# Staged weight preparation for the first-half Winograd gate/up units, with a later switch-over from the plain units and adjusted pacing

A Trainium2 kernel in Tile, reviewed for correctness before it was run.

## The reference

~~~python
import jax, jax.numpy as jnp
from jax import lax
import numpy as np
D_MODEL = 1024
BATCH = 1
SEQ = 1024
DEPTH = 1
DEC_BATCH = 1
DEC_SEQ = 32
PAST_LEN = 256
CHUNK = 64
HEAD_DIM = 64
H_MLSTM = 4
H_FOX = 8
G_GMLP = 4
D_MLSTM = H_MLSTM * HEAD_DIM
D_FOX = H_FOX * HEAD_DIM
D_GMLP = G_GMLP * HEAD_DIM
D_MIX = D_MLSTM + D_FOX + D_GMLP
MLP_CHUNK = 128
Q_BLOCK = 128
D_FF = ((8 * D_MODEL + 3 * 256 - 1) // (3 * 256)) * 256
IN_SIZES = (D_MLSTM, D_MLSTM, D_MLSTM, D_MLSTM, H_MLSTM, H_MLSTM, D_FOX, D_FOX, D_FOX, H_FOX, D_GMLP, D_GMLP)
N_IN = 4 * D_MLSTM + 2 * H_MLSTM + 3 * D_FOX + H_FOX + 2 * D_GMLP
ALPHA = (2 * DEPTH) ** 0.25
BETA = (8 * DEPTH) ** -0.25
LN_EPS = 1e-5
HN_EPS = 1e-6
FOX_SCALE = HEAD_DIM ** -0.5
kernel_name = "hybrid_mlstm_fox_gmlp_stream_step"
def _layer_norm(x, g, b):
    xf = x.astype(jnp.float32)
    mu = xf.mean(-1, keepdims=True)
    var = jnp.square(xf - mu).mean(-1, keepdims=True)
    return ((xf - mu) * lax.rsqrt(var + LN_EPS) * g + b).astype(x.dtype)
def _head_norm(h):
    mu = h.mean(-1, keepdims=True)
    var = jnp.square(h - mu).mean(-1, keepdims=True)
    return (h - mu) * lax.rsqrt(var + HN_EPS)
def _mlstm_chunk(carry, inp):
    C0, n0, m0 = carry
    q, k, v, li, lf = inp
    L = q.shape[1]
    bT = jnp.cumsum(lf, axis=1).transpose(0, 2, 1)
    liT = li.transpose(0, 2, 1)
    causal = jnp.tril(jnp.ones((L, L), bool))
    dmat = jnp.where(causal, bT[..., :, None] - bT[..., None, :] + liT[..., None, :], -jnp.inf)
    inter = m0[..., None] + bT
    m = jnp.maximum(inter, dmat.max(-1))
    w_intra = jnp.exp(dmat - m[..., None])
    w_inter = jnp.exp(inter - m)
    s = jnp.einsum('bthd,bshd->bhts', q, k) * w_intra
    num = (jnp.einsum('bhts,bshd->bthd', s, v)
           + jnp.einsum('bthk,bhkv->bthv', q, C0) * w_inter.transpose(0, 2, 1)[..., None])
    den = s.sum(-1) + jnp.einsum('bthk,bhk->bht', q, n0) * w_inter
    den = jnp.maximum(jnp.abs(den), jnp.exp(-m))
    h = num / den.transpose(0, 2, 1)[..., None]
    m_end = m[..., -1]
    w_end = jnp.exp(dmat[..., -1, :] - m_end[..., None])
    d0 = jnp.exp(inter[..., -1] - m_end)
    C1 = d0[..., None, None] * C0 + jnp.einsum('bhs,bshk,bshv->bhkv', w_end, k, v)
    n1 = d0[..., None] * n0 + jnp.einsum('bhs,bshk->bhk', w_end, k)
    return (C1, n1, m_end), h
def _mlstm(q, k, v, li, lf, state0, blk):
    B, S = q.shape[:2]
    nc = S // blk
    def to_blocks(a):
        return a.reshape(B, nc, blk, *a.shape[2:]).swapaxes(0, 1)
    final, h = lax.scan(_mlstm_chunk, state0,
                        (to_blocks(q), to_blocks(k), to_blocks(v), to_blocks(li), to_blocks(lf)))
    return h.swapaxes(0, 1).reshape(B, S, H_MLSTM, HEAD_DIM), final
def _fox_prompt(q, k, v, logf):
    B, S = q.shape[:2]
    nb = S // Q_BLOCK
    Ft = jnp.cumsum(logf, axis=1).transpose(0, 2, 1)
    qb = q.reshape(B, nb, Q_BLOCK, H_FOX, HEAD_DIM).swapaxes(0, 1)
    Fb = Ft.reshape(B, H_FOX, nb, Q_BLOCK).transpose(2, 0, 1, 3)
    pos_k = jnp.arange(S)
    def block(args):
        i, qi, Fi = args
        pos_q = i * Q_BLOCK + jnp.arange(Q_BLOCK)
        logits = (jnp.einsum('bthd,bshd->bhts', qi, k) * FOX_SCALE
                  + Fi[..., None] - Ft[:, :, None, :])
        logits = jnp.where(pos_k[None, :] <= pos_q[:, None], logits, -jnp.inf)
        p = jax.nn.softmax(logits, axis=-1)
        return jnp.einsum('bhts,bshd->bthd', p, v)
    out = lax.map(block, (jnp.arange(nb), qb, Fb))
    return out.swapaxes(0, 1).reshape(B, S, H_FOX, HEAD_DIM)
def _fox_sample(q, k, v, logf, k_c, v_c, logf_c):
    P, T = k_c.shape[1], q.shape[1]
    k_all = jnp.concatenate([k_c, k], axis=1)
    v_all = jnp.concatenate([v_c, v], axis=1)
    Ft = jnp.cumsum(jnp.concatenate([logf_c, logf], axis=1), axis=1).transpose(0, 2, 1)
    logits = (jnp.einsum('bthd,bshd->bhts', q, k_all) * FOX_SCALE
              + Ft[:, :, P:, None] - Ft[:, :, None, :])
    mask = jnp.arange(P + T)[None, :] <= (P + jnp.arange(T))[:, None]
    p = jax.nn.softmax(jnp.where(mask, logits, -jnp.inf), axis=-1)
    return jnp.einsum('bhts,bshd->bthd', p, v_all)
def _spatial_gate(u, vn, ws, bs):
    B, S, _ = u.shape
    L = min(S, MLP_CHUNK)
    w = jnp.where(jnp.tril(jnp.ones((L, L), bool)), ws[:, :L, :L], 0.0)
    vc = vn.reshape(B, S // L, L, G_GMLP, HEAD_DIM)
    z = jnp.einsum('gts,bnsgc->bntgc', w, vc) + bs[:, :L].T[None, None, :, :, None]
    return u * z.reshape(B, S, D_GMLP).astype(u.dtype)
def _layer(x, c, p, cache):
    (w_ada, b_ada, w_in, b_mlstm_i, b_mlstm_f, mlstm_norm_g, b_fox_f, gmlp_ln_g, gmlp_ln_b,
     gmlp_ws, gmlp_bs, w_o, ln1_g, ln1_b, w_gate, w_up, w_down, ln2_g, ln2_b) = p
    B, S, _ = x.shape
    dt = x.dtype
    f32 = jnp.float32
    mod = jax.nn.silu(c) @ w_ada + b_ada
    sh1, sc1, g1, sh2, sc2, g2 = jnp.split(mod[:, None, :], 6, axis=-1)
    h = x * (1 + sc1) + sh1
    split_at = np.cumsum(IN_SIZES)[:-1].tolist()
    mq, mk, mv, mo, mi, mf, fq, fk, fv, ff, gu, gv = jnp.split(h @ w_in, split_at, axis=-1)
    def heads(a, n):
        return a.reshape(B, S, n, HEAD_DIM).astype(f32)
    li = mi.astype(f32) + b_mlstm_i
    lf = jax.nn.log_sigmoid(mf.astype(f32) + b_mlstm_f)
    if cache is None:
        st0 = (jnp.zeros((B, H_MLSTM, HEAD_DIM, HEAD_DIM), f32),
               jnp.zeros((B, H_MLSTM, HEAD_DIM), f32),
               jnp.full((B, H_MLSTM), -jnp.inf, f32))
        blk = CHUNK
    else:
        st0 = (cache[3].astype(f32), cache[4].astype(f32), cache[5].astype(f32))
        blk = S
    hm, (C1, n1, m1) = _mlstm(heads(mq, H_MLSTM), heads(mk, H_MLSTM) * HEAD_DIM ** -0.5,
                              heads(mv, H_MLSTM), li, lf, st0, blk)
    hm = (_head_norm(hm) * mlstm_norm_g.reshape(H_MLSTM, HEAD_DIM)
          * jax.nn.sigmoid(heads(mo, H_MLSTM)))
    fk_h, fv_h = heads(fk, H_FOX), heads(fv, H_FOX)
    logf = jax.nn.log_sigmoid(ff.astype(f32) + b_fox_f)
    if cache is None:
        hf = _fox_prompt(heads(fq, H_FOX), fk_h, fv_h, logf)
    else:
        hf = _fox_sample(heads(fq, H_FOX), fk_h, fv_h, logf,
                         cache[0].astype(f32), cache[1].astype(f32), cache[2].astype(f32))
    vn = _layer_norm(gv, gmlp_ln_g, gmlp_ln_b)
    hg = _spatial_gate(gu, vn, gmlp_ws, gmlp_bs)
    mix = jnp.concatenate([hm.reshape(B, S, D_MLSTM).astype(dt),
                           hf.reshape(B, S, D_FOX).astype(dt), hg], axis=-1) @ w_o
    x = _layer_norm(ALPHA * x + (1 + g1) * mix, ln1_g, ln1_b)
    h = x * (1 + sc2) + sh2
    y = (jax.nn.silu(h @ w_gate) * (h @ w_up)) @ w_down
    x = _layer_norm(ALPHA * x + (1 + g2) * y, ln2_g, ln2_b)
    new = (fk_h.astype(dt), fv_h.astype(dt), logf.astype(dt),
           C1.astype(dt), n1.astype(dt), m1.astype(dt), vn)
    return x, new
def setup_inputs(seed: int = 0) -> dict:
    key = jax.random.key(seed)
    ks = jax.random.split(key, 40)
    cnt = [0]
    def nk():
        cnt[0] += 1
        return ks[cnt[0] - 1]
    def nrm(shape, s=1.0):
        return s * jax.random.normal(nk(), shape, jnp.float32)
    def uni(shape, lo, hi):
        return jax.random.uniform(nk(), shape, jnp.float32, lo, hi)
    return {
        'x_prompt': nrm((BATCH, SEQ, D_MODEL)),
        'x_sample': nrm((DEC_BATCH, DEC_SEQ, D_MODEL)),
        'cache_fox_k': nrm((DEPTH, DEC_BATCH, PAST_LEN, H_FOX, HEAD_DIM)),
        'cache_fox_v': nrm((DEPTH, DEC_BATCH, PAST_LEN, H_FOX, HEAD_DIM)),
        'cache_fox_logf': jax.nn.log_sigmoid(3.5 + nrm((DEPTH, DEC_BATCH, PAST_LEN, H_FOX))),
        'state_mlstm_C': nrm((DEPTH, DEC_BATCH, H_MLSTM, HEAD_DIM, HEAD_DIM), 0.5),
        'state_mlstm_n': nrm((DEPTH, DEC_BATCH, H_MLSTM, HEAD_DIM), 0.5),
        'state_mlstm_m': nrm((DEPTH, DEC_BATCH, H_MLSTM)),
        'c_prompt': nrm((BATCH, D_MODEL)),
        'c_sample': nrm((DEC_BATCH, D_MODEL)),
        'w_ada': nrm((DEPTH, D_MODEL, 6 * D_MODEL), 0.5 * D_MODEL ** -0.5),
        'b_ada': nrm((DEPTH, 6 * D_MODEL), 0.05),
        'w_in': nrm((DEPTH, D_MODEL, N_IN), D_MODEL ** -0.5),
        'b_mlstm_i': nrm((DEPTH, H_MLSTM), 0.1),
        'b_mlstm_f': uni((DEPTH, H_MLSTM), 3.0, 6.0),
        'mlstm_norm_g': 1.0 + nrm((DEPTH, D_MLSTM), 0.05),
        'b_fox_f': uni((DEPTH, H_FOX), 2.0, 5.0),
        'gmlp_ln_g': 1.0 + nrm((DEPTH, D_GMLP), 0.05),
        'gmlp_ln_b': nrm((DEPTH, D_GMLP), 0.05),
        'gmlp_ws': nrm((DEPTH, G_GMLP, MLP_CHUNK, MLP_CHUNK), MLP_CHUNK ** -0.5),
        'gmlp_bs': 1.0 + nrm((DEPTH, G_GMLP, MLP_CHUNK), 0.1),
        'w_o': nrm((DEPTH, D_MIX, D_MODEL), BETA * D_MIX ** -0.5),
        'ln1_g': 1.0 + nrm((DEPTH, D_MODEL), 0.05),
        'ln1_b': nrm((DEPTH, D_MODEL), 0.05),
        'w_gate': nrm((DEPTH, D_MODEL, D_FF), D_MODEL ** -0.5),
        'w_up': nrm((DEPTH, D_MODEL, D_FF), D_MODEL ** -0.5),
        'w_down': nrm((DEPTH, D_FF, D_MODEL), BETA * D_FF ** -0.5),
        'ln2_g': 1.0 + nrm((DEPTH, D_MODEL), 0.05),
        'ln2_b': nrm((DEPTH, D_MODEL), 0.05),
    }
def reference(x_prompt, x_sample, cache_fox_k, cache_fox_v, cache_fox_logf, state_mlstm_C, state_mlstm_n,
              state_mlstm_m, c_prompt, c_sample, w_ada, b_ada, w_in, b_mlstm_i, b_mlstm_f, mlstm_norm_g,
              b_fox_f, gmlp_ln_g, gmlp_ln_b, gmlp_ws, gmlp_bs, w_o, ln1_g, ln1_b, w_gate, w_up, w_down,
              ln2_g, ln2_b):
    xp, xs = x_prompt, x_sample
    new_p, new_s = [], []
    for l in range(DEPTH):
        p = (w_ada[l], b_ada[l], w_in[l], b_mlstm_i[l], b_mlstm_f[l], mlstm_norm_g[l], b_fox_f[l],
             gmlp_ln_g[l], gmlp_ln_b[l], gmlp_ws[l], gmlp_bs[l], w_o[l], ln1_g[l], ln1_b[l],
             w_gate[l], w_up[l], w_down[l], ln2_g[l], ln2_b[l])
        xp, st_p = _layer(xp, c_prompt, p, None)
        xs, st_s = _layer(xs, c_sample, p, (cache_fox_k[l], cache_fox_v[l], cache_fox_logf[l],
                                             state_mlstm_C[l], state_mlstm_n[l], state_mlstm_m[l]))
        new_p.append(st_p)
        new_s.append(st_s)
    def stk(lst, i):
        return jnp.stack([e[i] for e in lst], axis=0)
    return (xp, xs,
            stk(new_p, 0), stk(new_p, 1), stk(new_p, 2), stk(new_p, 3), stk(new_p, 4), stk(new_p, 5),
            stk(new_s, 0), stk(new_s, 1), stk(new_s, 2), stk(new_s, 3), stk(new_s, 4), stk(new_s, 5),
            stk(new_s, 6))
_drawn_inputs = setup_inputs
def setup_inputs(seed=0):
    import zlib
    import numpy as np
    out = dict(_drawn_inputs(seed))
    spreads = {}
    factors = {'cache_fox_logf': 31.829, 'mlstm_norm_g': 8.0, 'gmlp_bs': 3.118}
    for name, (base, spread) in spreads.items():
        noise = np.random.default_rng([zlib.crc32(name.encode()), seed]).standard_normal(out[name].shape)
        drawn = base * np.exp(spread * noise) if base else spread * noise
        out[name] = __import__('jax').numpy.asarray(drawn.astype(out[name].dtype))
    for name, factor in factors.items():
        out[name] = (out[name] * factor).astype(out[name].dtype)
    return out
~~~

## The kernel before

This version passed the check below.

Parts that the change does not touch are left out, as marked.

~~~python
from contextlib import ExitStack
import concourse.bass as bass
import concourse.tile as tile
from concourse import mybir
from concourse.masks import make_causal_mask, make_identity, make_upper_triangular
F32 = mybir.dt.float32
F32R = mybir.dt.float32r
AF = mybir.ActivationFunctionType
ALU = mybir.AluOpType
AX = mybir.AxisListType
PSUM = bass.MemoryType.PSUM
DRAM = bass.MemoryType.DRAM
P = 128
D = 1024
KT = 8
S = 1024
T = 1056
NS = 32
PAST = 256
GO = (0, 512)
GN = (512, 544)
QD = 2
MM = (((0, 256), (256, 512)), ((0, 272), (272, 544)))
LN = MM
WIDE = ((0, 512),)
GROUPS = ((0, 3), (3, 3), (6, 4), (10, 4), (14, 4), (18, 4))
WOB = 5
UPF = 0
LWE = 1
NB = (3, 2, 2)
PRE = 5
EB = 4
T1 = (0, 0, 0, 2)
XB, AB = (3, 6)
HPA = 200
MLB = (1, 2, 3, 4, 5)
RESE = "pp"
TAFF = ("aaaaaaaa", "aaaaaaav")
ORDER = "q0 f0 g q1 a f1 a g S q2 f2 k1p s a q3 f3 a v q4 f4 a q5 f5 o a m0 G0 q6 f6 a m1 G1p G2p q7 m2 f7 a m3 G3"
FP = (0, 1)
RAW = 3
WAKE = (10, 11)
WB = 3
FF = 22
SJ = 3
S0 = 3
PACE = 1.9
TS = 1
ALPHA = 2.0 ** 0.25
LN_EPS = 1e-5
HN_EPS = 1e-6
NEG = -1e30
def weave(*parts):
    parts = list(parts)
    while parts:
        for p in list(parts):
            if next(p, parts) is parts:
                parts.remove(p)
def f(ap):
    return ap.bitcast(F32)
class Kernel:
    def __init__(self, ctx, tc, d):
        self.ctx, self.tc, self.nc, self.d = ctx, tc, tc.nc, d
        self.n = 0
        self.phase = "start"
    def pool(self, name, bufs=1, ctx=None, **kw):
        if "space" not in kw:
            kw["reuse_waits"] = "tile"
        return (ctx or self.ctx).enter_context(self.tc.tile_pool(name=name, bufs=bufs, **kw))
    def t(self, pool, shape, dt=F32, tag=None, bufs=None):
        self.n += 1
        kw = {} if bufs is None else {"bufs": bufs}
        return pool.tile(shape, dt, tag=tag, name=f"{self.phase}_{tag}_{self.n}", **kw)
    def load(self, out, in_):
        self.lastload = self.nc.sync.dma_start(out, in_)
        return self.lastload
    def store(self, out, in_, eng=None):
        return (eng or self.nc.sync).dma_start(out, in_)
    def traced(self, part):
        n = len(self.nc.cur_bb.bb.instructions)
        next(part)
        return self.nc.cur_bb.bb.instructions[n:]
    def tie(self, ins, target, engines):
        for i in ins:
            if i.engine in engines and "DMA" not in type(i).__name__ and "Dma" not in type(i).__name__:
                self.tc.add_manual_dep(i, target.ins.name, mybir.DependencyInfo(
                    mybir.DependencyClass.NoSync, mybir.DependencyReason.SCHED_ONLY), reason="order")
    def weights(self, src, nk, ncol, eng=None, pool=None):
        nc = self.nc
        pool, width = (pool, 1024) if pool else (self.wp, 1056)
        out = []
        step = min(nk, 1056 // ncol)
        for k0 in range(0, nk, step):
            w = step * ncol
            raw = self.t(self.wp, [P, 1056], F32, "raw", RAW)
            self.load(raw[:, :w], src[:, k0 * ncol:k0 * ncol + w])
            hi = self.t(pool, [P, width], F32R, "whi", WB)
            lo = self.t(pool, [P, width], F32R, "wlo", WB)
            nc.scalar.copy(hi[:, :w], raw[:, :w])
            (eng or nc.vector).tensor_tensor(lo[:, :w], raw[:, :w], f(hi[:, :w]), ALU.subtract)
            self.raws = (self.raws if k0 else []) + [raw[:, k * ncol:(k + 1) * ncol] for k in range(step)]
            for k in range(step):
# ... lines 103 to 112 left out
    def constants(self):
# ... lines 114 to 116 left out
        self.colp = t([P, 92], "colp")
        self.ct = self.t(self.wp, [P, KT, 2], F32, "whi", WB)
        self.load(self.ct, d["cT"])
        self.ones32 = t([P, 32], "ones32")
# ... lines 121 to 145 left out
        self.cs = t([P, KT, 2], "cs")
        e = self.t(self.wp, [P, KT, 2], F32, "wlo", WB)
        nc.scalar.activation(e, self.ct, AF.Exp, scale=-1.0)
        nc.vector.tensor_scalar(e, e, 1.0, None, ALU.add)
# ... lines 150 to 155 left out
    def ada(self, units, pool, tag, bufs, ppool, ptag):
        self.phase = "ada"
        for _ in self.ada_parts(units, [self.ada_load(u, pool, tag, bufs) for u in units], ppool, ptag):
            pass
    def ada_load(self, u, pool, tag, bufs):
        raws = []
# ... lines 162 to 233 left out
    def pinned(self, first, *engines):
        for e in engines:
            chain = [i for i in self.nc.cur_bb.bb.instructions[first:] if i.engine == e]
            for a, b in zip(chain, chain[1:]):
                self.tc.add_manual_dep(b, a.name, mybir.DependencyInfo(
                    mybir.DependencyClass.NoSync, mybir.DependencyReason.SCHED_ONLY), reason="pinned")
    def fm_first(self, src):
        nc = self.nc
        N = 384
# ... lines 243 to 260 left out
        def unit(k):
            ada[k] = self.ada_parts((k,), (araw[k],), self.pt, "t")
            next(ada[k])
        def split(k):
            hi, lo = (self.t(self.wp, [P, 1056], F32R, x, WB)[:, :2 * N] for x in ("whi", "wlo"))
            nc.scalar.copy(hi, raw[k])
# ... lines 267 to 408 left out
    def evac_gv(self, tt, ps, n):
# ... lines 410 to 421 left out
        if tt == 8:
            self.store(self.d["o_vn"], v[:n])
    def evac_qk(self, h, act=False):
        nc = self.nc
        def evac(o, n, ps):
# ... lines 427 to 489 left out
    def gates(self):
# ... lines 491 to 502 left out
        R = 36
# ... lines 504 to 583 left out
        A = scan[1][:, 64:]
        E = small(R, 2)
# ... lines 586 to 589 left out
        EI = small(R, 2, 9)
# ... lines 591 to 632 left out
    def mlstm(self, j):
        self.phase = "mlstm"
        nc, mx = self.nc, self.mx
        L = P if j < 8 else NS
        C = self.C if j < 8 else self.Cs
# ... lines 638 to 877 left out
    def sample_decay(self):
# ... lines 879 to 889 left out
        F, M = (t([72, N], x, 1)[64:72] for x in ("mw", "mb"))
# ... lines 891 to 896 left out
    def fox_sample(self):
# ... lines 898 to 900 left out
        N = PAST + NS
# ... lines 902 to 1006 left out
    KORDER = ((2, 3, 4, 6, 7, 5, 0, 1), (6, 7, 0, 1, 2, 3, 4, 5))
    def operand(self, c, pool):
        if c == 0:
            if 0 not in self.hh:
# ... lines 1011 to 1033 left out
    def wo(self, c, st, cuts, eng, res=None):
# ... lines 1035 to 1040 left out
        for m in range(KT):
# ... lines 1042 to 1051 left out
            for p, (a, b) in zip(ps, cuts):
                if m:
                    self.gemm(p[:, :b - a], w, slice(0, P), lambda i: hh[a][:, ko[i], :b - a],
                              lambda i: hl[a][:, ko[i], :b - a])
                self.sublayer_end(c, z, m, p, "g1", st, a, b)
    def wo_range(self, st, a, b, order, kept, pool):
        nc, ko = self.nc, self.KORDER[0]
        hh, hl = self.hh[0][a], self.hl[0][a]
        st["order"] = order
        for m in order:
            self.phase = "wo0"
            if a == 0 and m % 2 == 0:
                self.wo_res(a, b, m)
            w = kept.get(m) or self.weights(self.d["w_o"][m], KT, P, None, pool if 3 <= m < 6 else None)
            if a == 0 and m in (5, 7):
                with self.tc.issue_after(self.lastload.ins):
# ... lines 1068 to 1070 left out
            ps = self.t(self.pg, [P, 512], F32, "g")
            self.gemm(ps[:, :b - a], [w[k] for k in ko], slice(0, P), lambda i: hh[:, ko[i], :b - a],
                      lambda i: hl[:, ko[i], :b - a])
            self.sublayer_end(0, self.z[0], m, ps, "g1", st, a, b)
            yield
# ... lines 1076 to 1092 left out
    def ln1(self, c, st, a, b):
        self.phase = f"lna{c}"
        nc, z, hh, hl, sl = self.nc, self.z[c], self.hh[c][a], self.hl[c][a], slice(a, b)
        r, e = self.ln_stats(st, sl)
        if c == 0:
            yield from self.ln1_pairs(z, hh, hl, sl, r, e)
            return
        for k in range(KT):
# ... lines 1101 to 1109 left out
            if c:
                self.store(self.dh[c][:, k, sl], h)
            nc.scalar.copy(hh[:, k, :b - a], h)
            nc.vector.tensor_tensor(hl[:, k, :b - a], h, f(hh[:, k, :b - a]), ALU.subtract)
    def ln1_pairs(self, z, hh, hl, sl, r, e):
        nc, n = self.nc, sl.stop - sl.start
        two = lambda x: x.unsqueeze(1).to_broadcast([P, 2, n])
        last = None
        for k in range(0, KT, 2):
# ... lines 1119 to 1121 left out
            with self.tc.issue_after(last.ins) if last else ExitStack():
                nc.vector.tensor_tensor(zk, zk, two(r), ALU.mult)
            last = nc.vector.tensor_tensor(zk, zk, two(e), ALU.add)
            h = self.t(self.p2, [P, 544], F32, "sil", 2)[:, :2 * n].rearrange("p (k n) -> p k n", k=2)
            for i in range(2):
                nc.scalar.activation(h[:, i], zk[:, i], AF.Identity, bias=self.lnb[:, k + i, 0:1],
                                     scale=self.lng[:, k + i, 0:1])
            self.store(self.dh[0][:, k:k + 2, sl], h)
            nc.scalar.copy(hh[:, k:k + 2, :n], h)
            nc.vector.tensor_tensor(hl[:, k:k + 2, :n], h, f(hh[:, k:k + 2, :n]), ALU.subtract)
    def ln1_res(self, c):
        self.phase = f"lna{c}"
# ... lines 1134 to 1150 left out
    def up_weights(self, j):
        return [self.weights(self.d["w_gu"][j][:, i * 1024:(i + 1) * 1024], KT, P) for i in range(2)]
    def up(self, c, j, act, pool, cuts, w=None):
        self.phase = f"up{c}"
        nc, hh, hl = self.nc, self.hh[c], self.hl[c]
        ah, al = act[j] = [self.t(pool, [P, GN[c]], F32R, x, 5) for x in ("acth", "actl")]
        w = w or self.up_weights(j)
        for a, b in cuts:
            ps = []
            for i in range(2):
                p = self.t((self.pg, self.pu)[i], [P, 512], F32, self.utag[i])[:, :b - a]
                self.gemm(p, w[i], slice(0, P), lambda k: hh[a][:, k, :b - a], lambda k: hl[a][:, k, :b - a])
                ps.append(p)
                if i == 0:
                    yield
                    self.phase = f"up{c}"
            if a == cuts[0][0]:
                sil = self.t(self.p2, [P, 544], F32, "sil", 2)
            s = sil[:, a:b]
            nc.scalar.activation(s, ps[0], AF.Exp, scale=-1.0)
            nc.scalar.activation(s, s, AF.Ln, bias=self.one)
            nc.scalar.activation(s, s, AF.Exp, scale=-1.0)
            nc.vector.tensor_tensor(s, ps[0], s, ALU.mult)
            nc.vector.tensor_tensor(s, ps[1], s, ALU.mult)
            nc.scalar.copy(ah[:, a:b], s)
            self.lastact = nc.vector.tensor_tensor(al[:, a:b], s, f(ah[:, a:b]), ALU.subtract)
            yield
            self.phase = f"up{c}"
    def sums(self):
        i = self.nsum
        self.nsum += 1
        blocks = lambda j: self.d["w_gu"][j].rearrange("p (b n) -> p b n", b=4)
        if i < FF - TS:
            with self.tc.issue_after(self.lastload.ins):
                self.store(self.dp[i], blocks(i)[:, 2:3].to_broadcast([P, 2, 512]))
        if GROUPS[-1][0] <= i - 1 < FF - TS:
            self.nc.gpsimd.dma_start(self.dp[i - 1], blocks(i - 1)[:, 0:4:3], accum_op=ALU.add)
    def sup_operand(self, c, ks):
        nc = self.nc
        n = GN[c] // 2
        if c:
            parts = [self.t(self.ph, [P, KT * 544], F32R, x, 1) for x in ("ah", "al")]
            pair = [[x[:, i:i + 2176].rearrange("p (k n) -> p k n", k=4) for x in parts] for i in (0, 2176)]
            self.T[c] = [[x[:, :, i:i + n] for x in q] for q in pair for i in (0, n)]
        else:
            new = lambda tag, w: [self.t(self.px, [P, 4, w], F32R, tag + x, 1) for x in "hl"]
            q, r, own = new("tx", 2 * n), new("ty", n), [x[0][n][:, 0:4, :n] for x in (self.hh, self.hl)]
            self.T[c] = [[x[:, :, i:i + n] for x in q] for i in (0, n)] + [r, own]
        a, b = slice(0, n), slice(n, 2 * n)
        def load(k):
            self.phase = "sup"
            if c:
                x, y = ((self.t(self.px, [P, 544], F32, z, 1) for z in ("c", "uv")) if k % 2 else
                        (f(self.t(self.px, [P, 544], F32R, z, 1)) for z in ("w2h", "w2l")))
            elif k % 2:
                z = self.t(self.px, [P, 1024], F32, "dp", 1)
                x, y = z[:, :512], z[:, 512:]
            else:
                x, y = (f(self.t(self.px, [P, 512], F32R, z, 1)) for z in ("w2h", "w2l"))
            self.load(x, self.dh[c][:, k])
            self.load(y, self.dh[c][:, k + 4])
# ... lines 1212 to 1214 left out
        for k in ks:
            self.phase = "sup"
            x, y = loaded.pop(k)
            tt = (nc.vector if c else nc.gpsimd).tensor_tensor
            tt(y[:, b], y[:, b], x[:, b], ALU.subtract)
            tt(x[:, b], x[:, a], x[:, b], ALU.subtract)
            tt(x[:, a], y[:, b], x[:, a], ALU.add)
            tt(y[:, a], x[:, a], y[:, a], ALU.subtract)
            for z, (h, l) in zip((x, y), pair) if c else ((x, q), (y[:, a], r)):
                nc.scalar.copy(h[:, k], z)
                nc.vector.tensor_tensor(l[:, k], z, f(h[:, k]), ALU.subtract)
            if k + 2 in ks:
                loaded[k + 2] = load(k + 2)
            yield
        if c:
            return
        self.phase = "sup"
        x = self.t(self.px, [P, 1024], F32, "dp", 1).rearrange("p (k n) -> p k n", k=4)
        self.load(x, self.dh[c][:, 0:4, b])
        for i, z in enumerate(("w2h", "w2l")):
            y = f(self.t(self.px, [P, 512], F32R, z, 1)).rearrange("p (k n) -> p k n", k=2)
            self.load(y, self.dh[c][:, 4 + 2 * i:6 + 2 * i, b])
            k = slice(2 * i, 2 * i + 2)
            nc.vector.tensor_tensor(y, y, x[:, k], ALU.subtract)
            h, l = own
            nc.scalar.copy(h[:, k], y)
            nc.vector.tensor_tensor(l[:, k], y, f(h[:, k]), ALU.subtract)
        yield
    def sup0(self, j, act, pool):
        self.phase = "sup"
        nc = self.nc
        tt, pp = nc.vector.tensor_tensor, nc.gpsimd.tensor_tensor
        hh, hl = self.hh[0], self.hl[0]
        ah, al = act[j] = [self.t(pool, [P, 512], F32R, x, 5) for x in ("acth", "actl")]
        raw = [self.t(self.wp, [P, 1056], F32, "raw", RAW)[:, :1024] for _ in range(2)]
        for i in range(2):
            self.load(raw[i], self.d["w_gu"][j][:, i * 1024:(i + 1) * 1024])
        lo, hi = slice(0, 512), slice(512, 1024)
        dp = self.t(self.px, [P, 1024], F32, "dp", 1)
        pp(dp[:, hi], raw[1][:, lo], raw[1][:, hi], ALU.add)
        pp(dp[:, lo], raw[1][:, lo], raw[0][:, lo], ALU.add)
        self.store(self.dp[j].rearrange("p b n -> p (b n)"), dp, nc.gpsimd)
        def split(h, l, x, eng):
            nc.scalar.copy(h, x)
            eng(l, x, f(h), ALU.subtract)
            return [(h[:, k * P:k * P + P], l[:, k * P:k * P + P]) for k in range(x.shape[1] // P)]
        big = lambda x, eng=tt: split(*(self.t(self.wp, [P, 1056], F32R, y, WB)[:, :1024] for y in ("whi", "wlo")), x, eng)
        w1 = big(raw[0])
        tt(raw[0][:, lo], raw[0][:, lo], dp[:, hi], ALU.add)
        tt(raw[0][:, hi], raw[0][:, hi], raw[0][:, lo], ALU.add)
        w3 = big(raw[0])
        w4 = big(dp, pp)
        w2 = split(*(self.t(self.px, [P, 512], F32R, x, 1) for x in ("w2h", "w2l")), raw[1][:, hi], tt)
        own = lambda t, k0: tuple(lambda k, x=x: x[t][:, k0 + k, :256] for x in (hh, hl))
        com = lambda i: tuple(lambda k, x=x: x[:, k] for x in self.T[0][i])
        a, b = slice(0, 256), slice(256, 512)
        banks = []
        def prod(w, x):
            if len(banks) % 2 == 0:
                banks.append(self.t(self.pg, [P, 512], F32, "g"))
                ps = banks[-1][:, a]
            else:
                banks.append(None)
                ps = banks[-2][:, b]
            self.pace(1.44)
            self.gemm(ps, w, slice(0, P), *x)
            return ps
        u1 = self.t(self.p2, [P, 272], F32, "tmp", 4)[:, :256]
        x = self.t(self.p2, [P, 544], F32, "sil", 2)[:, :512]
        uv = self.t(self.px, [P, 512], F32, "uv", 1)
        nc.scalar.copy(u1, prod(w1[:4], own(0, 0)))
        tt(x[:, a], prod(w1[4:], own(0, 4)), u1, ALU.add)
        tt(uv[:, a], u1, prod(w3[:4], com(0)), ALU.subtract)
        tt(uv[:, b], prod(w4[4:], com(1)), uv[:, a], ALU.add)
        tt(x[:, b], prod(w3[4:], own(256, 4)), uv[:, b], ALU.add)
        s = self.t(self.p2, [P, 544], F32, "sil", 2)[:, :512]
        nc.scalar.activation(s, x, AF.Exp, scale=-1.0)
        nc.scalar.activation(s, s, AF.Ln, bias=self.one)
        nc.scalar.activation(s, s, AF.Exp, scale=-1.0)
        tt(s, x, s, ALU.mult)
        two = lambda y: y.rearrange("p (t n) -> p t n", t=2)
        tt(two(uv), prod(w4[:4], com(3)).unsqueeze(1).to_broadcast([P, 2, 256]), two(uv), ALU.add)
        tt(uv[:, a], prod(w2, com(2)), uv[:, a], ALU.add)
        nc.vector.scalar_tensor_tensor(uv, uv, -1.0, s, ALU.mult, ALU.mult)
        nc.scalar.copy(ah, uv)
        self.lastact = tt(al, uv, f(ah), ALU.subtract)
    def own_again(self):
        self.phase = "sup"
        for k in range(4):
            r = self.t(self.p2, [P, 272], F32, "tmp", 4)[:, :256]
            self.load(r, self.dh[0][:, k, 256:])
            h, l = (x[0][256][:, k, :256] for x in (self.hh, self.hl))
            self.nc.scalar.copy(h, r)
            self.nc.vector.tensor_tensor(l, r, f(h), ALU.subtract)
    def sup(self, j, act, pool):
        self.phase = "sup"
        nc = self.nc
        tt = nc.vector.tensor_tensor
        hh, hl = self.hh[1], self.hl[1]
        ah, al = act[j] = [self.t(pool, [P, GN[1]], F32R, x, 5) for x in ("acth", "actl")]
        raw = [self.t(self.wp, [P, 1056], F32, "raw", RAW)[:, :1024] for _ in range(2)]
        raw.append(self.t(self.px, [P, 544], F32, "w2", 1)[:, :512])
        self.load(raw[0], self.d["w_gu"][j][:, :1024])
        self.load(raw[1], self.dp[j].rearrange("p b n -> p (b n)"))
        self.load(raw[2], self.d["w_gu"][j][:, 1536:])
        lo, hi = slice(0, 512), slice(512, 1024)
        def split(h, l, x):
            nc.scalar.copy(h, x)
            tt(l, x, f(h), ALU.subtract)
            return [(h[:, k * P:k * P + P], l[:, k * P:k * P + P]) for k in range(x.shape[1] // P)]
        big = lambda x: split(*(self.t(self.wp, [P, 1056], F32R, y, WB)[:, :1024] for y in ("whi", "wlo")), x)
        w1 = big(raw[0])
        tt(raw[0][:, lo], raw[0][:, lo], raw[1][:, hi], ALU.add)
        tt(raw[0][:, hi], raw[0][:, hi], raw[0][:, lo], ALU.add)
        w3 = big(raw[0])
        w4 = big(raw[1])
        w2 = split(*(self.t(self.px, [P, 544], F32R, x, 1)[:, :512] for x in ("w2h", "w2l")), raw[2])
        own = lambda t, k0: (lambda k: hh[t][:, k0 + k], lambda k: hl[t][:, k0 + k])
        com = lambda i: tuple(lambda k, x=x: x[:, k] for x in self.T[1][i])
        n = [0]
        def prod(w, x):
            n[0] += 1
            ps = self.t((self.pg, self.pu)[n[0] % 2], [P, 512], F32, self.utag[n[0] % 2])[:, :272]
            self.gemm(ps, w, slice(0, P), *x)
            return ps
        a, b = slice(0, 272), slice(272, 544)
        u1 = self.t(self.p2, [P, 272], F32, "tmp", 4)
        x = self.t(self.p2, [P, 544], F32, "sil", 2)
        uv = self.t(self.px, [P, 544], F32, "uv", 1)
        c = self.t(self.px, [P, 544], F32, "c", 1)
        nc.scalar.copy(u1, prod(w1[:4], own(0, 0)))
        tt(x[:, a], prod(w1[4:], own(0, 4)), u1, ALU.add)
        tt(uv[:, a], u1, prod(w3[:4], com(0)), ALU.subtract)
        tt(uv[:, b], prod(w4[4:], com(1)), uv[:, a], ALU.add)
        tt(x[:, b], prod(w3[4:], own(272, 4)), uv[:, b], ALU.add)
        s = self.t(self.p2, [P, 544], F32, "sil", 2)
        nc.scalar.activation(s, x, AF.Exp, scale=-1.0)
        nc.scalar.activation(s, s, AF.Ln, bias=self.one)
        nc.scalar.activation(s, s, AF.Exp, scale=-1.0)
        tt(s, x, s, ALU.mult)
        two = lambda y: y.rearrange("p (t n) -> p t n", t=2)
        tt(two(c), prod(w4[:4], com(3)).unsqueeze(1).to_broadcast([P, 2, 272]), two(uv), ALU.add)
        tt(c[:, a], prod(w2, com(2)), c[:, a], ALU.add)
        nc.vector.scalar_tensor_tensor(c, c, -1.0, s, ALU.mult, ALU.mult)
        nc.scalar.copy(ah, c)
        self.lastact = tt(al, c, f(ah), ALU.subtract)
    def last_weights(self, dst, units):
        nc = self.nc
        j0, nj = GROUPS[-1]
        w = nj * 256
        out = {}
        for i, (hi, lo) in zip(units, dst):
            raw = self.t(self.wp, [P, 1056], F32, "raw", RAW)
            self.load(raw[:, :w], self.d["w_dn"][i][:, j0 * 256:(j0 + nj) * 256])
            nc.scalar.copy(hi, raw[:, :w])
            (nc.gpsimd if LWE else nc.vector).tensor_tensor(lo, raw[:, :w], f(hi), ALU.subtract)
            out[i] = [(hi[:, k * 256:(k + 1) * 256], lo[:, k * 256:(k + 1) * 256]) for k in range(nj)]
        return out
    def down(self, c, g, act, cuts, st=None, kept=None, turns=iter(())):
        j0, nj = GROUPS[g]
        for m in st["order"] if st else range(KT):
            self.phase = f"dn{c}"
            if kept:
                w = kept[m // 2]
            elif m % 2 == 0:
                w = self.weights(self.d["w_dn"][m // 2][:, j0 * 256:(j0 + nj) * 256], nj, 256)
            for a, b in cuts:
                p = self.t((self.pg, self.pu)[m % 2], [P, 512], F32, self.utag[m % 2])
                self.gemm(p[:, :b - a], w, slice(m % 2 * P, m % 2 * P + P), lambda k: act[j0 + k][0][:, a:b],
                          lambda k: act[j0 + k][1][:, a:b])
                self.sublayer_end(c, self.z[c], m, p, "g2", st, a, b)
            next(turns, None)
    def ln2(self, c, st, a, b, aff, late=False):
        self.phase = f"lnb{c}"
# ... lines 1389 to 1404 left out
        for k in range(KT):
# ... lines 1406 to 1418 left out
            k0 = k if k >= 6 and c else k - k % 2
            if k % 2 or k0 == k and k >= 6 and c:
                (nc.scalar if k in self.scq else nc.sync).dma_start(
                    self.d["o_yT"][k0:k + 1, :, GO[c] + a:GO[c] + b].rearrange("k p n -> p k n"), z[:, k0:k + 1, sl])
            yield
    def mixers(self):
# ... lines 1425 to 1428 left out
        for h in range(8):
# ... lines 1430 to 1437 left out
            while parts:
                for p in list(parts):
                    if next(p, parts) is parts:
                        parts.remove(p)
                    else:
                        yield
    def paced(self, us):
        while True:
            yield self.pace(us)
    def pace(self, us):
        phase = self.phase
        self.debt += us
# ... lines 1450 to 1453 left out
    def run(self):
# ... lines 1455 to 1501 left out
        s0.close()
        after = ExitStack()
        after.enter_context(tc.issue_after(self.lastx.ins))
        self.load(self.rowp, d["rowp"][:, 0:272])
        self.load(self.rowq, d["rowp"][:, 272:784])
# ... lines 1507 to 1510 left out
        self.pl = self.pada = self.pool("pl", ctx=sl)
        w1 = d["w_in_v"]
        rest = [18, 19] + list(range(8, 16))
        def more(n):
            for u in rest[:n]:
                self.ada((u,), self.pl, "late", 2, self.pt, "t")
            del rest[:n]
        more(T1[0])
        se = ExitStack()
        pe = self.pool("pe", ctx=se, side="right")
        def group(units):
            def go():
                first = len(nc.cur_bb.bb.instructions)
                target = self.lastmm
                for _ in self.ada_parts(units, raws, self.pt, "t"):
                    pass
                self.tie(nc.cur_bb.bb.instructions[first:], target, (mybir.EngineType.PE,))
                self.phase = "tm"
            raws = [self.ada_load(u, pe, "early", EB) for u in units]
            return go
        self.tm_unit(w1[0], 264, self.evac_v(0))
        self.tm_unit(w1[1], 264, self.evac_v(1), between={0: group((16, 17))})
        se.close()
        s2 = ExitStack()
        self.mx = self.pool("mx0", ctx=s2)
        more(T1[2])
        gates = self.gates()
        next(gates)
        more(T1[3])
        self.foxbufs = (2, 2, 2, 2, 3)
        self.heads = {}
        def emit(x):
            eng = nc.gpsimd if x[-1] == "p" else nc.vector
            x = x.rstrip("p")
            i = int(x[1:] or 0)
            if x[0] == "g":
                next(gates, None)
                return ()
            if x[0] == "f":
# ... lines 1550 to 1554 left out
            elif x[0] == "k":
                self.fm_unit(w3[0], self.evac_mqk(3, 0.125), eng=eng)
            elif x[0] == "S":
                self.sample_decay()
            elif x[0] == "G":
                self.tm_unit(w2[2 + i % 2], 256, (self.evac_gv, self.evac_gmlp)[i % 2],
                             range(4 * (i // 2), 4 + i // 2 * 5), eng=eng)
            elif x[0] == "s":
                self.mlstm_states()
            elif x[0] == "a":
                more(1)
            else:
                self.tm_unit(w2["vo".index(x)], 256, self.evac_raw((self.dmv, self.dmo)["vo".index(x)]), eng=eng)
            return ()
        for x in ORDER.split():
            if x[0] in "fm" and HPA:
                with tc.high_priority(HPA):
                    weave(*[iter(emit(y)) for y in x.split("+")])
            else:
                weave(*[iter(emit(y)) for y in x.split("+")])
        after.close()
        self.nextm = 4
        s2.close()
        sl.close()
        self.pz = self.pool("pz")
        self.p2 = self.pool("p2")
        self.hh, self.hl, self.z = {}, {}, {}
        self.operand(0, self.ph)
        with tc.issue_after(self.lastq.ins):
            self.wo_mix(0, self.KORDER[0][:6])
        for h in range(QD, PRE):
            self.fm_unit(w3[1 + h], self.evac_qk(h), (1,))
        self.wo_mix(0, self.KORDER[0][6:])
        self.z[0] = self.t(self.pz, [P, KT, GN[0]], F32, "z0", 1)
# ... lines 1589 to 1594 left out
            kept = {}
            weave(self.wo_range(st, *MM[0][0], range(KT), kept, pw))
            del kept[0], kept[1]
            weave(self.wo_range(st, *MM[0][1], (2, 6, 7, 3, 4, 5, 0, 1), kept, pw), self.ln1(0, st, *MM[0][0]))
        weave(self.ln1(0, st, *MM[0][1]))
        with ExitStack() as s7:
            pq = self.pada = self.pool("pq", ctx=s7)
            for u, h in enumerate(range(PRE, 8)):
                self.fm_unit(w3[1 + h], self.evac_qk(h, True), (1,))
                if u:
                    self.ada((18 + 2 * u, 19 + 2 * u), pq, "late", 6, self.pt, "t")
        self.ln1_res(0)
        sn.close()
        s1.close()
        s4 = ExitStack()
        self.mx = self.pool("mx1", ctx=s4, side="right")
        self.foxbufs = (2, 1, 1, 1, 2)
        self.mix = self.mixers()
        self.debt = -3.0
        next(self.mix)
        s5 = ExitStack()
        pa = self.pool("pa0", ctx=s5)
        s6 = ExitStack()
        self.px = self.pool("px0", ctx=s6)
        operand = self.sup_operand(0, range(4))
        self.pu, self.utag = self.pg, "gg"
        act = {}
        last = len(GROUPS) - 1
        for g, (j0, nj) in enumerate(GROUPS):
            if g == WOB:
                s3.close()
                self.pu, self.utag = self.pool("pu", 3, space=PSUM), "gu"
                pb = self.pb = self.pool("pb", side="right")
                weave(self.up(0, j0 + 1, act, pa, MM[0]))
                self.operand(1, pb)
                with tc.issue_after(self.lastz.ins):
                    self.wo_mix(1, self.KORDER[1])
                stb = self.ln_begin(nc.gpsimd)
                self.wo(1, stb, MM[1], nc.vector, pb)
                self.operand(1, pb)
                def norm():
                    for a, b in MM[1]:
                        yield from self.ln1(1, stb, a, b)
                self.sums()
                def fill():
                    for j in range(j0 + 2, j0 + nj):
                        self.sums()
                        yield from self.up(0, j, act, pa, MM[0])
                weave(fill(), norm())
                continue
            for j in range(j0 + (g > 0), j0 + nj + (g < last)):
                if S0 <= j < GROUPS[-1][0]:
                    self.sup0(j, act, pa)
                    continue
                if j == GROUPS[-1][0]:
                    self.own_again()
                for _ in self.up(0, j, act, pa, WIDE if 0 < j < GROUPS[-1][0] else MM[0]):
                    self.pace(5.7 if 0 < j < GROUPS[-1][0] else 2.85)
                if j < S0:
                    with tc.issue_after(self.lastact.ins):
                        next(operand, None)
                        next(operand, None)
            if g == WOB - 1:
                for _ in self.mix:
                    pass
                s6.close()
                s4.close()
                self.pn = self.pool("pn", side="right")
                st = self.ln_begin(nc.gpsimd, sum=False)
                self.down(0, g, act, WIDE, st)
            else:
                self.down(0, g, act, WIDE, turns=self.paced(nj * 0.71))
        st.update(pivot=False, sum=True)
        self.down(0, last, act, MM[0], st)
        self.ln1_res(1)
        self.st0 = st
        s5.close()
        pa = self.pool("pa1")
        act = {}
        self.px = self.pool("px")
        operand = self.sup_operand(1, range(4))
        next(operand)
        def norm0():
            for a, b in LN[0]:
                yield from self.ln2(0, self.st0, a, b, "aaaaaaaa")
        norm0 = norm0()
        turns = [1, 1, 2, 2, 2, 1] * 2
        for g, (j0, nj) in enumerate(GROUPS):
            for j in range(j0 + (g > 0), min(j0 + nj + (g < last), FF - TS)):
                if self.nsum <= FF - TS:
                    self.sums()
                if j >= SJ:
                    self.sup(j, act, pa)
                    with tc.issue_after(self.lastact.ins):
                        for _ in range(turns.pop(0) if turns else 0):
                            next(norm0, None)
                    continue
                for i, _ in enumerate(self.up(1, j, act, pa, MM[1])):
                    if 0 < 2 * j + i // 2 < 5 and i % 2:
                        with tc.issue_after(self.lastact.ins):
                            next(operand, None)
            if g < last:
                st = self.ln_begin(nc.gpsimd, sum=False) if g == last - 1 else None
                self.down(1, g, act, MM[1], st)
        st.update(pivot=False, sum=True, order=(4, 5, 6, 7, 0, 1, 2, 3))
        n = nj * 256
        t = self.t(self.pz, [P, 4, n], F32R, "z0", 1)
        w = self.last_weights(((t[:, 0], t[:, 1]), (t[:, 2], t[:, 3])), (2, 3))
        act2 = dict(act)
        for half, (a, b) in enumerate(LN[1][::-1]):
            if half == 0:
                wt = {j: self.up_weights(j) for j in range(FF - TS, FF)}
            for j in range(FF - TS, FF):
                weave(self.up(1, j, (act, act2)[half], pa, ((a, b),), wt[j]))
            if half:
                st["late"] = st["order"][6:]
            else:
                h, l = (self.t(pb, [P, KT * 272], F32R, f"{x}{a}", 1) for x in ("ah", "al"))
                w.update(self.last_weights(((h[:, :n], l[:, :n]), (h[:, n:2 * n], l[:, n:2 * n])), (0, 1)))
            self.down(1, last, (act, act2)[half], ((a, b),), st, w, end if half else iter(()))
            self.scq = (6,) if half else ()
            end = self.ln2(1, st, a, b, TAFF[half], True)
            if half:
                weave(end)
            else:
                next(end)
def build(tc, d):
    with ExitStack() as ctx:
        Kernel(ctx, tc, d).run()
_OUTS = {
# ... lines 1725 to 1728 left out
def _layout(inputs):
# ... lines 1730 to 1732 left out
    def units(w, ncol):
        K, N = w.shape
# ... lines 1735 to 1754 left out
    w = g["w_in"][0]
    mq, mk, mv, mo, mi, mf, fq, fk, fv, ff, gu, gv = np.split(
        w, np.cumsum([256, 256, 256, 256, 4, 4, 512, 512, 512, 8, 256]).tolist(), axis=1)
    a["w_in_v"] = np.concatenate([units(np.concatenate([fv[:, :256], mi, mf], axis=1), 264),
# ... lines 1759 to 1763 left out
    a["w_o"] = units(g["w_o"][0], 128)
    a["w_gu"] = np.concatenate([units(g["w_gate"][0], 128), units(g["w_up"][0], 128)], axis=-1)
    a["w_dn"] = units(g["w_down"][0], 256)
    a["wsT"] = g["gmlp_ws"][0].transpose(2, 0, 1)
# ... lines 1768 to 1777 left out
def _collect(r):
# ... lines 1779 to 1782 left out
    def state(C, m):
        C = np.stack([C[64 * i:64 * i + 64, :, 65 * i:65 * i + 65] for i in range(2)])
        C = C.transpose(2, 0, 1, 3).reshape(1, 1, 4, 64, 65)
# ... lines 1786 to 1792 left out
def program(arrays):
    import concourse.bacc as bacc
    nc = bacc.Bacc("TRN2", target_bir_lowering=False, num_devices=1, dynamic_dma_scratch_size=4096)
    d = {k: nc.dram_tensor(k, v.shape, mybir.dt.from_np(v.dtype), kind="ExternalInput").ap()
         for k, v in arrays.items()}
    for k, s in _OUTS.items():
        d[k] = nc.dram_tensor(k, s, F32, kind="ExternalOutput").ap()
# ... lines 1800 to 1809 left out
~~~

## The change

The weight work of `sup0` (loads, block sums, hi/lo splits) moves into a five-stage generator `sup_prep`. The next unit's weights can then be prepared between the current unit's products, or near the end of a `down` pass. The product with `w[2]` is issued earlier and the pace drops to 1.7. The switch from plain `up` to `sup0` moves from unit 3 to unit 4, and the block sums of unit 3, which the second half still needs, are built in DRAM by a store and an accumulating DMA.

~~~diff
--- before.py
+++ after.py
@@ -42,10 +42,11 @@
 WAKE = (10, 11)
 WB = 3
 FF = 22
 SJ = 3
-S0 = 3
-PACE = 1.9
+S0 = 4
+PACE = 1.7
+W4 = lambda nc: nc.gpsimd
 TS = 1
 ALPHA = 2.0 ** 0.25
 LN_EPS = 1e-5
 HN_EPS = 1e-6
@@ -1175,12 +1176,14 @@
             nc.scalar.copy(ah[:, a:b], s)
             self.lastact = nc.vector.tensor_tensor(al[:, a:b], s, f(ah[:, a:b]), ALU.subtract)
             yield
             self.phase = f"up{c}"
+    def blocks(self, j):
+        return self.d["w_gu"][j].rearrange("p (b n) -> p b n", b=4)
     def sums(self):
         i = self.nsum
         self.nsum += 1
-        blocks = lambda j: self.d["w_gu"][j].rearrange("p (b n) -> p b n", b=4)
+        blocks = self.blocks
         if i < FF - TS:
             with self.tc.issue_after(self.lastload.ins):
                 self.store(self.dp[i], blocks(i)[:, 2:3].to_broadcast([P, 2, 512]))
         if GROUPS[-1][0] <= i - 1 < FF - TS:
@@ -1239,63 +1242,86 @@
             h, l = own
             nc.scalar.copy(h[:, k], y)
             nc.vector.tensor_tensor(l[:, k], y, f(h[:, k]), ALU.subtract)
         yield
-    def sup0(self, j, act, pool):
-        self.phase = "sup"
+    def sup_prep(self, j):
         nc = self.nc
         tt, pp = nc.vector.tensor_tensor, nc.gpsimd.tensor_tensor
-        hh, hl = self.hh[0], self.hl[0]
-        ah, al = act[j] = [self.t(pool, [P, 512], F32R, x, 5) for x in ("acth", "actl")]
-        raw = [self.t(self.wp, [P, 1056], F32, "raw", RAW)[:, :1024] for _ in range(2)]
-        for i in range(2):
-            self.load(raw[i], self.d["w_gu"][j][:, i * 1024:(i + 1) * 1024])
         lo, hi = slice(0, 512), slice(512, 1024)
-        dp = self.t(self.px, [P, 1024], F32, "dp", 1)
-        pp(dp[:, hi], raw[1][:, lo], raw[1][:, hi], ALU.add)
-        pp(dp[:, lo], raw[1][:, lo], raw[0][:, lo], ALU.add)
-        self.store(self.dp[j].rearrange("p b n -> p (b n)"), dp, nc.gpsimd)
         def split(h, l, x, eng):
             nc.scalar.copy(h, x)
             eng(l, x, f(h), ALU.subtract)
             return [(h[:, k * P:k * P + P], l[:, k * P:k * P + P]) for k in range(x.shape[1] // P)]
         big = lambda x, eng=tt: split(*(self.t(self.wp, [P, 1056], F32R, y, WB)[:, :1024] for y in ("whi", "wlo")), x, eng)
-        w1 = big(raw[0])
+        self.phase = "sup"
+        w = self.w[j] = {}
+        raw = [self.t(self.wp, [P, 1056], F32, "raw", RAW)[:, :1024] for _ in range(2)]
+        for i in range(2):
+            self.load(raw[i], self.d["w_gu"][j][:, i * 1024:(i + 1) * 1024])
+        dp = self.t(self.px, [P, 1024], F32, "dp", 1)
+        pp(dp[:, hi], raw[1][:, lo], raw[1][:, hi], ALU.add)
+        pp(dp[:, lo], raw[1][:, lo], raw[0][:, lo], ALU.add)
+        self.store(self.dp[j].rearrange("p b n -> p (b n)"), dp, nc.gpsimd)
+        yield
+        self.phase = "sup"
+        w[1] = big(raw[0])
+        yield
+        self.phase = "sup"
+        w[2] = split(*(self.t(self.px, [P, 512], F32R, x, 1) for x in ("w2h", "w2l")), raw[1][:, hi], tt)
+        yield
+        self.phase = "sup"
         tt(raw[0][:, lo], raw[0][:, lo], dp[:, hi], ALU.add)
         tt(raw[0][:, hi], raw[0][:, hi], raw[0][:, lo], ALU.add)
-        w3 = big(raw[0])
-        w4 = big(dp, pp)
-        w2 = split(*(self.t(self.px, [P, 512], F32R, x, 1) for x in ("w2h", "w2l")), raw[1][:, hi], tt)
+        w[3] = big(raw[0])
+        yield
+        self.phase = "sup"
+        w[4] = big(dp, W4(nc).tensor_tensor)
+        yield
+    def sup0(self, j, act, pool, after):
+        self.phase = "sup"
+        nc = self.nc
+        tt = nc.vector.tensor_tensor
+        hh, hl, w = self.hh[0], self.hl[0], self.w.pop(j)
+        ah, al = act[j] = [self.t(pool, [P, 512], F32R, x, 5) for x in ("acth", "actl")]
         own = lambda t, k0: tuple(lambda k, x=x: x[t][:, k0 + k, :256] for x in (hh, hl))
         com = lambda i: tuple(lambda k, x=x: x[:, k] for x in self.T[0][i])
         a, b = slice(0, 256), slice(256, 512)
         banks = []
         def prod(w, x):
+            self.pace(1.44)
             if len(banks) % 2 == 0:
                 banks.append(self.t(self.pg, [P, 512], F32, "g"))
                 ps = banks[-1][:, a]
             else:
                 banks.append(None)
                 ps = banks[-2][:, b]
-            self.pace(1.44)
             self.gemm(ps, w, slice(0, P), *x)
             return ps
+        def then():
+            next(after, None)
+            self.phase = "sup"
         u1 = self.t(self.p2, [P, 272], F32, "tmp", 4)[:, :256]
         x = self.t(self.p2, [P, 544], F32, "sil", 2)[:, :512]
         uv = self.t(self.px, [P, 512], F32, "uv", 1)
-        nc.scalar.copy(u1, prod(w1[:4], own(0, 0)))
-        tt(x[:, a], prod(w1[4:], own(0, 4)), u1, ALU.add)
-        tt(uv[:, a], u1, prod(w3[:4], com(0)), ALU.subtract)
-        tt(uv[:, b], prod(w4[4:], com(1)), uv[:, a], ALU.add)
-        tt(x[:, b], prod(w3[4:], own(256, 4)), uv[:, b], ALU.add)
+        then()
+        nc.scalar.copy(u1, prod(w[1][:4], own(0, 0)))
+        tt(x[:, a], prod(w[1][4:], own(0, 4)), u1, ALU.add)
+        then()
+        m7 = prod(w[2], com(2))
+        then()
+        tt(uv[:, a], u1, prod(w[3][:4], com(0)), ALU.subtract)
+        tt(uv[:, b], prod(w[4][4:], com(1)), uv[:, a], ALU.add)
+        tt(uv[:, a], m7, uv[:, a], ALU.add)
+        tt(x[:, b], prod(w[3][4:], own(256, 4)), uv[:, b], ALU.add)
+        then()
         s = self.t(self.p2, [P, 544], F32, "sil", 2)[:, :512]
         nc.scalar.activation(s, x, AF.Exp, scale=-1.0)
         nc.scalar.activation(s, s, AF.Ln, bias=self.one)
         nc.scalar.activation(s, s, AF.Exp, scale=-1.0)
         tt(s, x, s, ALU.mult)
         two = lambda y: y.rearrange("p (t n) -> p t n", t=2)
-        tt(two(uv), prod(w4[:4], com(3)).unsqueeze(1).to_broadcast([P, 2, 256]), two(uv), ALU.add)
-        tt(uv[:, a], prod(w2, com(2)), uv[:, a], ALU.add)
+        tt(two(uv), prod(w[4][:4], com(3)).unsqueeze(1).to_broadcast([P, 2, 256]), two(uv), ALU.add)
+        then()
         nc.vector.scalar_tensor_tensor(uv, uv, -1.0, s, ALU.mult, ALU.mult)
         nc.scalar.copy(ah, uv)
         self.lastact = tt(al, uv, f(ah), ALU.subtract)
     def own_again(self):
@@ -1618,8 +1644,18 @@
         self.px = self.pool("px0", ctx=s6)
         operand = self.sup_operand(0, range(4))
         self.pu, self.utag = self.pg, "gg"
         act = {}
+        self.w, prep = {}, None
+        for j in range(SJ, S0):
+            self.store(self.dp[j], self.blocks(j)[:, 2:3].to_broadcast([P, 2, 512]))
+            nc.gpsimd.dma_start(self.dp[j], self.blocks(j)[:, 0:4:3], accum_op=ALU.add)
+        def turns(us, prep):
+            for m in range(8):
+                self.pace(us)
+                for _ in range(4 if m == 6 else 0):
+                    next(prep, None)
+                yield
         last = len(GROUPS) - 1
         for g, (j0, nj) in enumerate(GROUPS):
             if g == WOB:
                 s3.close()
@@ -1643,18 +1679,24 @@
                 weave(fill(), norm())
                 continue
             for j in range(j0 + (g > 0), j0 + nj + (g < last)):
                 if S0 <= j < GROUPS[-1][0]:
-                    self.sup0(j, act, pa)
+                    if prep is None:
+                        prep = self.sup_prep(j)
+                    for _ in prep:
+                        pass
+                    more = j + 1 < min(j0 + nj + 1, GROUPS[-1][0])
+                    prep = self.sup_prep(j + 1) if more else None
+                    self.sup0(j, act, pa, prep or iter(()))
                     continue
                 if j == GROUPS[-1][0]:
                     self.own_again()
                 for _ in self.up(0, j, act, pa, WIDE if 0 < j < GROUPS[-1][0] else MM[0]):
                     self.pace(5.7 if 0 < j < GROUPS[-1][0] else 2.85)
                 if j < S0:
                     with tc.issue_after(self.lastact.ins):
-                        next(operand, None)
-                        next(operand, None)
+                        for _ in range(2 if j < 3 else 6):
+                            next(operand, None)
             if g == WOB - 1:
                 for _ in self.mix:
                     pass
                 s6.close()
@@ -1662,9 +1704,11 @@
                 self.pn = self.pool("pn", side="right")
                 st = self.ln_begin(nc.gpsimd, sum=False)
                 self.down(0, g, act, WIDE, st)
             else:
-                self.down(0, g, act, WIDE, turns=self.paced(nj * 0.71))
+                if S0 <= j0 + nj + 1 < GROUPS[-1][0]:
+                    prep = self.sup_prep(j0 + nj + 1)
+                self.down(0, g, act, WIDE, turns=turns(nj * 0.71, prep or iter(())))
         st.update(pivot=False, sum=True)
         self.down(0, last, act, MM[0], st)
         self.ln1_res(1)
         self.st0 = st
~~~

## The check

The check is the build for the chip, then a run in the instruction-level simulator with its race detector on. The run must end, and the outputs must be finite and agree with the reference within bounds. The ways it can end:

A. it passes
B. a data race: two accesses to the same memory (SBUF, PSUM or DRAM) that nothing orders, a PSUM bank conflict among them
C. a semaphore race: a wait that different increments can meet, or an increment or clear that is not ordered with a wait and can change what the wait sees
D. deadlock or hang: instructions wait on each other for ever, whether the build finds the cycle, the simulator stops, or the run times out
E. NaN or inf turns up in an output or on the way
F. wrong values: finite, but they differ from the reference by more than the check allows
G. a read of memory that was never written or still holds another tile's data, or an access out of bounds
H. the build refuses the kernel: no space, an operand or instruction that the hardware rules do not allow, or a check of the builder such as low-precision accumulation
I. the chip stops the program with an error

## The review, before the run

**Slots of `whi`/`wlo` (WB = 3).** Unit j holds w1, w3 and w4.
- Stage 2 of j+1 comes after `prod(w[1][4:], ...)`, stage 4 after `prod(w[3][4:], ...)`, and stage 5 after `prod(w[4][:4], com(3))`. Each new tile takes a slot whose last reader is already in the code.
- In `down`, four stages run after m = 6. The live tiles are then the `down` weights, w1 and w3, which makes three. w4 comes after the m = 7 product. Safe.

**`raw` (3), `dp` (1), `w2h`/`w2l` (1).**
- Both raws of j are finished in stages 3 and 4, before stage 1 of j+1.
- `dp` of j is last read by w4 and by its store, both before `sup0(j)`.
- w2 of j+1 follows `m7 = prod(w[2], com(2))`. Safe.

**Generator counts.** `sup_prep` has five yields and `sup0` has five `then()` calls; any remainder is drained by `for _ in prep`. The targets handed over by `down` are 4, 7, 11 and 15, which are the first units of the next groups. At 6, 10, 14 and 17 `more` is false. Safe.

**PSUM.** `m7` sits in the first half of the second bank, and the next product fills the other half. Clearing written bits leaves finished data in place, as the Trainium skill's PSUM page says. `m7` is read after the third bank has been written, so tag `g` needs two buffers. The pool's size is not shown, but two is the likely minimum. Each vector add has one PSUM input.

**Algebra in `sup0`.** `uv[:, b]` is formed from `uv[:, a]` before `m7` is added, and the w4 product is added to both halves afterwards. The sums are the same as before.

**`dp[3]`.** Block 2 is broadcast into both halves, then blocks 0 and 3 are accumulated. This is the form `sums` uses, and it equals what `sup0(3)` stored. Both DMAs name the same tile, so they should be ordered. The range of `self.dp` is not shown.

**Operands of `up(0, 3)`: the least trusted place.** With `S0 = 4`, unit 3 goes through `up` with `WIDE` and reads `hh[0][:, k, :512]` for all eight k.
- `sup_operand(0, ...)` ends with a block that overwrites part of that operand. `own` is `x[0][n][:, 0:4, :n]` with n = 256. The block writes the difference `tt(y, y, x[:, k], ALU.subtract)` there, as hi and lo.
- `hh[0][256]` must be a view of columns 256 to 511 of `hh[0][0]`. `ln1` writes the second cut through it, and `WIDE` reads it through key 0. `own_again` exists to restore it before unit 18.

When does that block run? The old code advanced the generator twice after each of units 0, 1 and 2. Those six steps had to complete it, because `sup0(3)` consumed `com(3)`, which is `own`. The new code has `range(2 if j < 3 else 6)`, so units 0 to 2 still take two steps each. The overwrite is therefore still issued after `up(0, 2)`, now ahead of `up(0, 3)`. The six steps at j = 3 find nothing left to do.

Tile keeps program order on these bytes, so there is no race. `up(0, 3)` reads the difference of the upper and lower feature blocks in place of features 0 to 511 for tokens 256 to 511. Gate and up are both wrong there.

`act[3]` enters `down` in group (3, 3). It is 128 of 2816 hidden units, about 4.5%, or about a fifth of the rms of y. After the final norm the error is of order 0.05 to 0.1 on 256 prompt rows. That is far above what the hi/lo splitting is built to hold. Everything stays finite.

For this to be harmless, the last step would have to come after `up(0, 3)`. Nothing in the code delays it.

Chances: A 5%, B 2%, C 1%, D 4%, E 1%, F 83%, G 2%, H 2%, I 0%.

Forecast: F.

## The result

The version gave wrong values.

~~~text
output 0 (1, 1024, 1024): relative error 6.663e-02 (under 2e-2 is asked for); farthest at (0, 374, 946): -0.3406212627887726 for 0.7373262643814087
output 1 (1, 32, 1024): relative error 2.795e-06 (under 2e-2 is asked for); farthest at (0, 20, 591): -2.4677164554595947 for -2.4677348136901855
output 2 (1, 1, 1024, 8, 64): relative error 5.274e-07 (under 2e-2 is asked for); farthest at (0, 0, 522, 1, 38): 0.21166306734085083 for 0.2116662859916687
output 3 (1, 1, 1024, 8, 64): relative error 5.413e-07 (under 2e-2 is asked for); farthest at (0, 0, 453, 0, 53): -2.9102909564971924 for -2.910287380218506
output 4 (1, 1, 1024, 8): relative error 2.358e-06 (under 2e-2 is asked for); farthest at (0, 0, 844, 2): -0.4746415615081787 for -0.47464582324028015
output 5 (1, 1, 4, 64, 64): relative error 2.470e-06 (under 2e-2 is asked for); farthest at (0, 0, 3, 8, 52): 0.5191248655319214 for 0.5191299319267273
output 6 (1, 1, 4, 64): relative error 1.810e-06 (under 2e-2 is asked for); farthest at (0, 0, 3, 28): 0.8941650986671448 for 0.8941683769226074
output 7 (1, 1, 4): relative error 5.456e-07 (under 2e-2 is asked for); farthest at (0, 0, 3): 1.7969965934753418 for 1.796994924545288
output 8 (1, 1, 32, 8, 64): relative error 5.902e-07 (under 2e-2 is asked for); farthest at (0, 0, 13, 5, 33): -2.589339256286621 for -2.5893356800079346
output 9 (1, 1, 32, 8, 64): relative error 5.751e-07 (under 2e-2 is asked for); farthest at (0, 0, 24, 1, 15): 2.3084845542907715 for 2.308481454849243
output 10 (1, 1, 32, 8): relative error 2.200e-06 (under 2e-2 is asked for); farthest at (0, 0, 24, 2): -0.38721755146980286 for -0.3872208893299103
output 11 (1, 1, 4, 64, 64): relative error 2.181e-06 (under 2e-2 is asked for); farthest at (0, 0, 2, 61, 30): 0.4267739951610565 for 0.4267772436141968
output 12 (1, 1, 4, 64): relative error 1.738e-06 (under 2e-2 is asked for); farthest at (0, 0, 2, 25): -0.7281662225723267 for -0.7281684875488281
output 13 (1, 1, 4): relative error 5.625e-07 (under 2e-2 is asked for); farthest at (0, 0, 0): 1.792271614074707 for 1.7922704219818115
output 14 (1, 1, 32, 256): relative error 5.975e-07 (under 2e-2 is asked for); farthest at (0, 0, 8, 243): 2.4393422603607178 for 2.4393460750579834
~~~

## Why

**Fault.** With `S0 = 4`, unit 3 moves from `sup0` to the plain path, but the operand it reads has already been overwritten.

For group 0 the loop `range(j0 + (g > 0), j0 + nj + (g < last))` visits j = 0, 1, 2 and 3. All four now go through `self.up(...)`. Units 1 to 3 use `WIDE`, so they read `hh[0][:, k, :512]` for k = 0 to 7 and need the true features of all 512 tokens.

`sup_operand(0, range(4))` ends with a block that writes into this operand. Its target is `own`, built from `x[0][n][:, 0:4, :n]` with n = 256. The block stores there, as hi and lo, the result of `nc.vector.tensor_tensor(y, y, x[:, k], ALU.subtract)`. For tokens 256 to 511, features 0 to 511 become upper feature block minus lower.

**When it runs.** The printed part of the generator yields once per k in 0 to 3 and once after that block. That is five yields, or six if the left-out lines hold one more. Before the change, two steps after each of units 0, 1 and 2 made six, and `sup0(3)` then consumed `own` as `com(3)`. That version passed, so six steps complete the block.

The changed line `for _ in range(2 if j < 3 else 6):` still gives units 0 to 2 two steps each. The block is therefore issued after `up(0, 2)` and before `up(0, 3)`. The six steps at j = 3 have nothing left to run. Nothing races: the read and write are ordered, in the wrong order for unit 3.

**The message.** Unit 3 supplies 128 of 2816 hidden features, with gate and up both wrong for tokens 256 to 511. Output 0 fails at 6.663e-02, and its farthest point is token 374, inside that range. Outputs 2 to 14 do not depend on the gate/up stage and agree.

Output 1 agrees at 2.795e-06. Its rows pass through `sup(3)` in the second half, and their products use both halves of `dp[3]`. The new store and accumulating DMA for `dp[3]` are therefore right.

**Repair.** None is shown. A small one keeps the last block back until `up(0, 3)` has been issued, for example `for _ in range((2, 2, 0, 6)[j]):` in place of the changed line (not run). It works for five yields or six: four steps come before unit 2 and reach at most k = 3, and the rest follow unit 3. Preparation of unit 4 starts later, inside `down`, so `com(3)` is ready and the tiles `dp`, `w2h` and `w2l` are taken in the same order as now. This cures the read itself. Setting `S0` back to 3 would also avoid it (not run).

`PACE`, `W4`, the staged `sup_prep`, the earlier `m7` product and the `blocks` helper play no part in this path. That none of them holds a second fault is read from the code, not run apart.

**Not settled.** Only the farthest point is printed, not the list of wrong rows. The normalisation of the relative error is not shown, nor is the line that makes `hh[0][256]` a view of `hh[0][0]`. That it is a view follows from `ln1` writing per cut while `WIDE` reads through key 0.

## On a chip

Yes. The overwrite and the read follow each other in an order the program itself sets, so a chip would compute the same wrong rows without reporting an error. This rests on the code; nothing was run on a chip.

## The review in hindsight

The review was right in letter and in cause. The deciding step was counting generator steps against the new schedule: "The old code advanced the generator twice after each of units 0, 1 and 2. Those six steps had to complete it, because `sup0(3)` consumed `com(3)`". From there it saw that `range(2 if j < 3 else 6)` leaves those six steps ahead of `up(0, 3)`. It had already followed `own` back to the tile that `WIDE` reads. `own_again`, which rebuilds the same columns before unit 18, confirmed that plain units need them restored.

The clearing of `dp[3]` also held, as output 1 shows.

One loose point is the size of the error. The review expected "of order 0.05 to 0.1 on 256 prompt rows". The tool reports 6.663e-02 for the whole of output 0. If that is a norm over all 1024 rows and only 256 are wrong, those rows are off by about 0.13. This does not touch the forecast, since either figure is above the bound.

## What to carry to other kernels

When a switch-over point between two code paths moves, list which buffers the second path rewrites in place, and check that every unit still on the first path is issued before the rewrite or after the buffer has been restored. Where the rewrite sits in a generator, count its steps per trip under the old and the new schedule; a larger count on a later trip does nothing if earlier trips have already exhausted it. Ordered accesses are no proof of correctness: here nothing raced, and the values were wrong.
